# A change to a kernel

A Trainium2 kernel in raw Bass. Each change is traced through the code before it is run; then its result is given, and at the end why.

## The inputs

From the reference program:

~~~python
D_MODEL = 1024
BATCH = 1
SEQ = 512
DEPTH = 1
N_META = 16
BLOCK_Q = 128
EPS = 1e-6
NEG_INF = -1e30
SSM_WIDTH = D_MODEL // 2
SSM_GROUP = 16
SSM_GROUPS = SSM_WIDTH // SSM_GROUP
SSM_STATE = 64
DT_MIN = 1e-3
DT_MAX = 1e-1
ATT_HEADS = 4
QK_DIM = 64
V_DIM = 2 * QK_DIM
ATT_WIDTH = ATT_HEADS * V_DIM
QK_COLS = ATT_HEADS * 2 * QK_DIM
IN_COLS = SSM_WIDTH + 2 * QK_COLS + ATT_WIDTH + 2 * D_MODEL
SPLITS = (SSM_WIDTH,
          SSM_WIDTH + QK_COLS,
          SSM_WIDTH + 2 * QK_COLS,
          SSM_WIDTH + 2 * QK_COLS + ATT_WIDTH,
          SSM_WIDTH + 2 * QK_COLS + ATT_WIDTH + D_MODEL)
D_FF = ((8 * D_MODEL // 3 + 127) // 128) * 128
CONV_W = 3
DEPTH_2 = 2
CHUNK = 64
D_MIX = D_MODEL
GROUP_W = D_MIX // 4
NORM_EPS = 1e-6
MASK_VALUE = -1e30
GATE_FLOOR = 1e-20
A_KERNEL = 31
B_HEADS = 4
B_DK = GROUP_W // B_HEADS
B_DV = GROUP_W // B_HEADS
C_HEADS = 4
C_HEADDIM = GROUP_W // C_HEADS
C_GROUPS = 2
C_STATE = 128
C_CONV = 4
D_HEADS = 4
D_Q_RANK = 256
def setup_inputs(seed=0):
    out = dict(first_inputs(seed))
    for name, value in second_inputs(seed + 1).items():
        if name != "x":
            out[name + "_2"] = value
    return out
def setup_inputs(seed=0):
    import zlib
    import numpy as np
    out = dict(_drawn_inputs(seed))
    spreads = {}
    factors = {'ssm_a_re': 8.0,
     'ssm_a_im': 2.803,
     'ssm_log_dt': 2.808,
     'ssm_b_re': 3.942,
     'ssm_b_im': 3.935,
     'ssm_c_re': 3.981,
     'ssm_c_im': 3.941,
     'ssm_glu_b': 8.0,
     'q_norm_g': 4.218,
     'k_norm_g': 4.335,
     'subln_g': 3.981,
     'conv_b': 6.959,
     'post_norm_g_2': 3.042,
     'a_dw_b_2': 4.817,
     'a_ln_g_2': 8.0,
     'a_ln_b_2': 8.0,
     'a_pw_b_2': 5.95,
     'b_norm_g_2': 6.365,
     'c_norm_g_2': 3.848,
     'd_qa_g_2': 8.0,
     'd_kva_g_2': 8.0}
    for name, (base, spread) in spreads.items():
        noise = np.random.default_rng([zlib.crc32(name.encode()), seed]).standard_normal(out[name].shape)
        drawn = base * np.exp(spread * noise) if base else spread * noise
        out[name] = jnp.asarray(drawn.astype(out[name].dtype))
    for name, factor in factors.items():
        out[name] = (out[name] * factor).astype(out[name].dtype)
    return out
~~~

## The kernel

This version passes the check below. Parts that the changes do not touch are left out, as marked.

~~~python
from contextlib import ExitStack
import numpy as np
import concourse.bass as bass
from concourse import mybir
F32 = mybir.dt.float32
I32 = mybir.dt.int32
ACT = mybir.ActivationFunctionType
ALU = mybir.AluOpType
AX = mybir.AxisListType
P = 128
D = 1024
KD = D // P
NMETA = 16
SEQ = 512
T = SEQ + NMETA
H = T // 2
WSLOTS = 4
# ... lines 18 to 20 left out
LAYERS = 2
NPROJ = 28
# ... lines 23 to 28 stand in the diff
NSC = 17712
NB4 = T // 4
# ... lines 31 to 36 left out
CONSTS = [("ident", P), ("ones", P), ("pair64", P), ("mult", 28), ("lvl", 256), ("dist", T), ("mlamask", SEQ), ("causal", P),
          ("negslope", HEADS + 1), ("invf", 1), ("sgn", 1), ("sel4", 4 * P), ("keep", SEQ), ("fold", NMETA)]
def columns(table):
    at, out = 0, {}
# ... lines 41 to 47 left out
PHASE1 = ["u0", "u1", "u2", "u3", "q0", "q1", "nq0", "q2", "nq1", "q3", "nq2", "k0", "nq3", "tr0", "tr1", "tr2", "tr3",
          "k1", "nk0", "km", "none", "x0r", "x0i", "x1r", "x1i", "x2r", "x2i", "x3r", "x3i", "k2", "nk1", "k3", "nk2"]
BANK = {name: i % 4 for i, name in enumerate(PHASE1)}
BANK |= {"km": 1, "k1": 3, "nk2": 2, "nk3": 3, "y0": 0, "y1": 3, "y2": 3, "y3": 3}
# ... lines 52 to 70 left out
EARLY = (WO + 1, 1)
# ... lines 72 to 82 left out
    def __call__(self, name, add=1):
# ... lines 84 to 87 left out
def build(nc, a, out):
    with ExitStack() as ctx:
        def sb(name, shape, dt=F32):
            return ctx.enter_context(nc.sbuf_tensor(name, shape, dt))
        SEMS = {}
# ... lines 93 to 95 left out
        PS = [ctx.enter_context(nc.psum_tensor(f"PS{p}", [P, 2, 512], F32)) for p in range(4)]
# ... lines 97 to 101 left out
        for p in range(4):
            sem(f"act_full{p}")
            sem(f"dve_full{p}")
            sem(f"free{p}")
        for k in range(KD):
            sem(f"x_in{k}")
# ... lines 108 to 114 stand in the diff
                     "o_root", "o_norm", "glu_th", "ys_ready", "mix_ready", "h_ready", "ffc", "ffg", "hid_done", "small_in",
                     "b_tok", "a_sq", "gate_th", "c_th", "c_x", "c_acb", "c_cme", "d_root", "d_qe", "d_trig_arg", "d_trig", "d_q",
                     "d_sc", "d_ex", "d_wt", "y_sq", "pos_in", "a_act", "a_dve", "a_mul", "b_act", "b_dve", "b_mul",
                     "b_zero", "c_act", "c_dve", "c_in", "c_mul", "c_tok", "d_misc", "d_mul", "d_tok", "d_tr", "g_used",
                     "par2_in", "w2_free", "x1_ready", "x2", "y_done", "dt_ready", "sq_sum", "y_sum", "sa_ready", "tb_ready", "snap", "ff_p", "ff_u", "n_read", "g_snap", "g_read", "g_c", "g_t"):
            sem(name)
        ring = sb("ring", [P, WSLOTS, 1024])
        X = sb("X", [P, KD, T])
        HN = sb("HN", [P, KD, T])
        R = sb("R", [P, T])
        PJ = sb("PJ", [P, NPROJ, T])
# ... lines 126 to 129 left out
        def c(name, lo=0, n=None, rows=P):
            s, e = CC[name]
            return cst[0:rows, s + lo:e if n is None else s + lo + n]
        def v1(name, k=0, n=1):
            return par1[:, V1[name][0] + k:V1[name][0] + k + n]
        at = [0]
        def cut(n, *shape):
            s = at[0]
            at[0] += n
            assert at[0] <= NSC, at[0]
            v = SC[:, s:s + n]
            if len(shape) == 2:
                v = v.rearrange("p (a b) -> p a b", a=shape[0])
            if len(shape) == 3:
                v = v.rearrange("p (a b c) -> p a b c", a=shape[0], b=shape[1])
            return v
# ... lines 146 to 167 left out
        PHASES = [(PH[:, 0, 0, :], PH[:, 0, 1, :]), (PH[:, 1, 0, :], PH[:, 1, 1, :]), (PX, V2F[:, 1024:1024 + T])]
        PHASES.append(PHASES[0])
        gate_room = PJ[:].rearrange("p a b -> p (a b)")[:, 12 * T:28 * T]
# ... lines 171 to 175 left out
        RT = X
        at[0] = 0
        SX = cut(3 * 2 * T, 3, 2, T)
        WC = cut(2 * T, 2, T)
        JK = cut(P)
        WT = cut(5 * P, 5, P)
        OR = cut(HEADS * 5 * P, HEADS * 5, P)
# ... lines 183 to 191 stand in the diff
        junk = sb("junk", [P, 8])
        at[0] = 0
        JK2 = cut(T)
        at[0] = 0
        TH = cut(4 * T, 4, T)
        at[0] = 0
# ... lines 198 to 202 left out
        SA = cut(2 * 4 * 512, 2, 4, 512)
        TB = cut(4 * 4 * 257, 4, 4, 257)
        at[0] = 13374
        SN = cut(2 * 2 * 257, 2, 2, 257)
# ... lines 207 to 209 left out
        at[0] = 2 * 514
        UW = cut(4 * 257, 4, 257)
        at[0] = at_bv
        D3B = cut(7 * 256, 7, 256)
        D24B = TB.rearrange("p a b c -> p (a b c)")
        D24A = PJ[:].rearrange("p a b -> p (a b)")[:, NFF * SEQ:NFF * SEQ + 3072].rearrange("p (x a b) -> p x a b", x=3, a=4)
        hid = PJ[:].rearrange("p a b -> p (a b)")[:, 0:NFF * SEQ].rearrange("p (a b) -> p a b", a=NFF)
        FIRST2 = hid[:, NFF - 1, 0:257]
        KH = NFF // 2
# ... lines 219 to 235 left out
        at[0] = 0
# ... lines 237 to 268 left out
        KRR = R[:, 0:SEQ]
        AC4 = R[0:4, 0:SEQ]
# ... lines 271 to 276 left out
        HNY = HN[:, :, 0:SEQ]
# ... lines 278 to 285 left out
        QR = PJ2[:, 20:24, :]
        KF = PJ2[:, 24:28, :]
# ... lines 288 to 299 stand in the diff
        @block.sync
        def _(sp):
            n = Tally("sp", sp, SEMS)
            head = 3 * P + 28
            sp.dma_start(cst[:, 0:head], a["cst"][:, 0:head]).then_inc(SEMS["ones_in"], 16)
            sp.dma_start(par1[:, :], a["par1"]).then_inc(SEMS["par_in"], 16)
            w = a["wst"]
            def load(k):
                if k >= WSLOTS:
                    sp.wait_ge(*n(f"w_free{k % WSLOTS}"))
                sp.dma_start(ring[:, k % WSLOTS, :], w[k]).then_inc(SEMS[f"w_ready{k % WSLOTS}"], 16)
            n.base["w_free3"] = 1
            def x_half(h):
                for t in range(0, KD, 2):
                    sp.dma_start(X[:, t:t + 2, HX[h]], a["xT"][t:t + 2, :, HX[h]].rearrange("a p c -> p a c"))                        .then_inc(SEMS[f"x_in{4 * h + t // 2}"], 16)
# ... lines 315 to 320 left out
            sp.dma_start(cst[:, head:], a["cst"][:, head:]).then_inc(SEMS["cst_in"], 16)
# ... lines 322 to 324 left out
            for t in range(KD):
                sp.dma_start(X[:, t, :], a["xT"][t]).then_inc(SEMS["x_again"], 16)
# ... lines 327 to 334 left out
        def _(pe):
# ... lines 336 to 339 left out
            def put(p, counted=True):
                pe.wait_ge(*n.now(f"free{p}"))
                if counted:
                    n.base[f"free{p}"] = n.base.get(f"free{p}", 0) + 1
# ... lines 344 to 347 left out
            def norm_sum(h):
                if h == 0:
                    put(0, False)
                for k in (0, 1, 2, 3, KD - 1):
# ... lines 352 to 356 left out
                    ins = mm(PS[0][:, h, 0:H], c("ones"), HN[:, k, HX[h]], start=(k == 0), stop=(k == KD - 1))
# ... lines 358 to 362 left out
            pe.wait_ge(SEMS["ones_in"], 16)
            def proj_half(j, h):
                p = BANK[f"u{j}"]
                if h == 0:
                    slot(j)
                    put(p)
                for b in range(KD):
                    if j == 0:
                        chunk_in(b)
                    ins = mm(PS[p][:, h, 0:H], ring[:, j, b * P:b * P + P], HN[:, b, HX[h]], start=(b == 0), stop=(b == KD - 1))
                    if h == 1 and b == 0:
# ... lines 374 to 385 stand in the diff
                ins.then_inc(SEMS[f"act_full{p}"], 1)
            def sumsq(name):
# ... lines 388 to 395 stand in the diff
            def s5_out(a):
                p = BANK[f"y{a}"]
                pe.wait_ge(*n("s5_s"))
                put(p)
# ... lines 400 to 409 left out
            proj_half(2, 0)
# ... lines 411 to 419 stand in the diff
            pe.wait_ge(*n("bb_raw"))
            pe.wait_ge(*n("bb"))
            for g in range(4):
                p = BANK[f"tr{g}"]
                put(p)
                for x in range(8):
                    ins = nc.tensor.transpose(ps(p)[:, x * P:x * P + P], BB[:, g // 2, 8 * (g % 2) + x, :], c("ident"))
# ... lines 427 to 429 left out
            p = BANK["km"]
            put(p)
# ... lines 432 to 437 left out
            proj(9, BANK["k1"])
            sumsq("nk0")
            pe.wait_ge(*n("s5_bt"))
            for a_ in range(4):
                for r in range(2):
                    p = BANK[f"x{a_}{'ri'[r]}"]
# ... lines 444 to 456 left out
            def meta(b0):
# ... lines 458 to 461 left out
                if b0:
                    ins.then_inc(SEMS["v_part"], 1)
            for b in range(KD):
# ... lines 465 to 468 left out
                for t in range(1, 5):
                    q0 = TILES[t][0]
                    if (b, t) == (0, 4):
                        put(2)
                    ins = mm(PS[t // 2][:, t % 2, :], HN[:, b, q0:q0 + P],
                             ring[:, b // 2, (b % 2) * 512:(b % 2) * 512 + 512], start=(b == 0), stop=(b == KD - 1))
# ... lines 475 to 483 left out
                    s5_out({1: 1, 4: 2, 6: 3}[b])
# ... lines 485 to 493 stand in the diff
                sa, sv = (2 + 2 * i) % 4, (3 + 2 * i) % 4
                s_ = GS[:, i % 2]
                left = (ring[:, sa, 0:512], ring[:, sa, 512:1024], s_[:, 1], s_[:, 0], s_[:, 3], s_[:, 2], ring[:, sv, 512:1024])[x]
                right = (glo[0], ghi[0], GT4[:, 1], GT4[:, 0], ghi[1], GT4[:, 2], GT4[:, 3])[x]
# ... lines 498 to 506 left out
                if at > 1:
                    old = GATES[at - 2]
                    if old in GSNAP:
                        pe.wait_ge(SEMS["g_snap"], GSNAP[old])
# ... lines 511 to 517 stand in the diff
            def place(p):
# ... lines 519 to 543 stand in the diff
                    k0 = TILES[b][0]
                    o = PS[0][:, 0, (b - 1) * P:(b - 1) * P + rows] if b else PS[3][:, 1, 0:rows]
# ... lines 546 to 552 stand in the diff
                    ins = mm(PS[1][0:rows, 0, 0:P], WT[:, b, 0:rows], V[:, b, bass.ds(h * P, P)],
                             start=(b == 0), stop=(b == t))
                ins.then_inc(SEMS["act_full1"], 1)
            n("wt_ready", 2)
            pe.wait_ge(SEMS["cst_in"], 16)
# ... lines 558 to 560 left out
            put(0, False)
            put(1, False)
# ... lines 563 to 588 left out
            pe.wait_ge(SEMS["g_snap"], len(GSNAP))
            pe.wait_ge(SEMS["g_read"], len(GREAD))
            pe.wait_ge(*n("ys_gelu"))
            for m in range(4):
# ... lines 593 to 602 stand in the diff
                        if h == 0 and b == 1 and m == 0:
                            freed(ins, 2)
                ins.then_inc(SEMS[f"act_full{m}"], 1)
            pe.wait_ge(*n("o_norm"))
# ... lines 607 to 613 stand in the diff
            for i in range(2):
                for k in range(WSLOTS):
                    s = (2 + k) % 4
                    slot(s)
# ... lines 618 to 629 stand in the diff
                        ins.then_inc(SEMS[f"dve_full{p}"], 1)
            n.base["sq_ready"] += 12
# ... lines 632 to 634 left out
            def bank_free(at):
                assert at == done[0]
                done[0] += 1
                if at < 8:
                    if at % 2 == 0:
                        put(at // 2, False)
# ... lines 641 to 648 left out
            half = [slice(14 + 257 * h, 271 + 257 * h) for h in range(2)]
            def product(i, x):
# ... lines 651 to 653 left out
                left = (ring[:, sa, 0:512], ring[:, sa, 512:1024], s_[:, 1], s_[:, 0], s_[:, 3], s_[:, 2], ring[:, sv, 512:1024])[x]
                rows = PJ[:, 12:20, :] if i < WO else HN[:, :, :]
                lo, hi = ([rows[:, r:r + 4, q] for q in half] for r in (0, 4))
                right = (lo[0], hi[0], TB[:, 1], TB[:, 0], hi[1], TB[:, 2], TB[:, 3])[x]
# ... lines 658 to 711 left out
            def down(g, xs):
# ... lines 713 to 723 left out
                for m in sorted({m for m, _ in steps}):
                    for x in xs:
                        if x == 2 and m == steps[0][0]:
                            pe.wait_ge(*n("sa_ready"))
                        for q in range(4):
                            if steps[q][0] != m:
                                continue
                            b, w0 = steps[q][1], q * P
                            left = (ring[:, sa, w0:w0 + P], ring[:, sa, 512 + w0:512 + w0 + P], SA[:, j % 2, 1, w0:w0 + P],
                                    SA[:, j % 2, 0, w0:w0 + P], SA[:, j % 2, 3, w0:w0 + P], SA[:, j % 2, 2, w0:w0 + P],
                                    ring[:, sv, 512 + w0:512 + w0 + P])[x]
                            right = (hid[:, b, 0:256], hid[:, KH + b, 0:256], hid_t(1, b, 1)[:, 0], hid_t(0, b, 1)[:, 0],
# ... lines 736 to 754 left out
            for l in range(LAYERS):
# ... lines 756 to 829 left out
                def b_diag():
                    pe.wait_ge(*n("b_mul"))
                    for cc in range(2):
                        take(6 + cc)
                        mm(bank(6 + cc), c("pair64"), MB[:, cc, :], start=True, stop=True).then_inc(SEMS[f"bd{6 + cc}"], 1)
# ... lines 835 to 891 left out
                def b_sums():
                    pe.wait_ge(*n("b_tok"))
                    for cc in range(2):
                        take(4 + cc)
                        mm(bank(4 + cc), c("pair64"), SQB[:, cc, :], start=True, stop=True).then_inc(SEMS[f"ba{4 + cc}"], 1)
# ... lines 897 to 1173 left out
        def _(act):
# ... lines 1175 to 1181 left out
            act.wait_ge(SEMS["eps_ready"], 1)
            def log_exp():
                nc.scalar.preload_act_table_set("natural_log_exp_and_others")
            def norm(src, ready, nb=2, width=H):
                log_exp()
                for k in range(KD):
                    ready(k)
                    af(HN[:, k, 0:nb * width], src[:, k, :], ACT.Square).then_inc(SEMS["sq_ready"], 1)
                root(nb, width)
            def root(nb=2, width=H):
                act.wait_ge(*n("act_full0"))
                step(af(R[:, 0:nb * width].rearrange("p (a b) -> p a b", a=nb), PS[0][:, 0:nb, 0:width], ACT.Ln,
                        bias=epsc[:, 0:1], scale=1.0 / D))
                af(R[:, 0:nb * width], R[:, 0:nb * width], ACT.Exp, scale=-0.5).then_inc(SEMS["rms_root"], 1)
            log_exp()
            act.wait_ge(SEMS["par_in"], 16)
            af(s5c[:, 0, :], par1[:, V1["ldt"][0]:V1["ldt"][1]], ACT.Exp).then_inc(SEMS["s5_dt"], 1)
            for h, q in enumerate(HX):
                for k in range(KD):
                    act.wait_ge(SEMS[f"x_in{4 * h + k // 2}"], 16)
                    af(HN[:, k, q], X[:, k, q], ACT.Square).then_inc(SEMS["sq_ready"], 1)
                act.wait_ge(*n("act_full0"))
                step(af(R[:, q], PS[0][:, h, 0:H], ACT.Ln, bias=epsc[:, 0:1], scale=1.0 / D))
                af(R[:, q], R[:, q], ACT.Exp, scale=-0.5).then_inc(SEMS["rms_root"], 1)
            act.wait_ge(*n("trig_arg"))
            af(MG[:, :, :], MG[:, :, :], ACT.Exp)
            af(lamc[:, 2:4], lamc[:, 0:2], ACT.Exp)
# ... lines 1209 to 1211 left out
            af(DK.rearrange("p a (i n) -> p a i n", i=4),
               MG[:, :, 4].rearrange("p (i a) -> p a i", a=4).unsqueeze(3).broadcast_to([P, 4, 4, NB4]),
               ACT.Copy).then_inc(SEMS["dk"], 1)
            log_exp()
# ... lines 1216 to 1231 stand in the diff
            evac1("u0", 0)
            evac1("u1", 1)
            act.wait_ge(SEMS["s5_in"], 16)
            for r in range(2):
                ins = af(BB[:, r, :, 0:32], RAW[:, r, :, :], ACT.Copy)
# ... lines 1237 to 1241 left out
            evac1("q0", 4)
# ... lines 1243 to 1252 left out
            for g in range(4):
                p = BANK[f"tr{g}"]
                act.wait_ge(*n(f"act_full{p}"))
                af(SBT[:, g // 2, 8 * (g % 2):8 * (g % 2) + 8, :].rearrange("p k n -> p (k n)"), ps(p), ACT.Copy)\
                    .then_inc(SEMS[f"free{p}"], 1)
# ... lines 1258 to 1265 left out
            ins.then_inc(SEMS[f"free{p}"], 1)
# ... lines 1267 to 1270 left out
            for a_ in range(4):
                for r in range(2):
                    p = BANK[f"x{a_}{'ri'[r]}"]
                    act.wait_ge(*n(f"act_full{p}"))
                    af(two(XS[:, a_, r, :]), halves(p), ACT.Copy).then_inc(SEMS[f"free{p}"], 1)
                mark("s5_x")
            def s5_y_done(a):
                act.wait_ge(*n(f"act_full{BANK[f'y{a}']}"))
                act.sem_inc(SEMS["s5_s_free"], 1)
            def s5_y(a):
# ... lines 1281 to 1284 left out
                ins.then_inc(SEMS[f"free{p}"], 1)
# ... lines 1286 to 1298 left out
            act.wait_ge(*n("v_zero"))
            act.wait_ge(*n("s5_ph_free", 3))
            act.wait_ge(*n("v_part"))
            af(V[:, 0, :], PS[0][:, 0, :], ACT.Copy).then_inc(SEMS["v_fold"], 1)
            for t in range(1, 5):
                if t in (1, 2, 4):
                    act.wait_ge(*n(f"act_full{t // 2}"))
                ins = af(V[:, t, :], PS[t // 2][:, t % 2, :], ACT.Copy)
                if t in (1, 3):
                    ins.then_inc(SEMS[f"free{t // 2}"], 1)
            act.wait_ge(*n("v_part"))
            af(V[0:NMETA, 0, :], PS[2][0:NMETA, 1, :], ACT.Copy).then_inc(SEMS["free2"], 1)
            mark("v_ready")
# ... lines 1312 to 1339 stand in the diff
                    col = 2 * (t % 3) + j
# ... lines 1341 to 1353 stand in the diff
                af(OR[0:rows, h * 5 + t, :], PS[1][0:rows, 0, 0:P], ACT.Copy, scale=rs).then_inc(SEMS["free1"], 1)
# ... lines 1355 to 1388 left out
            step(af(st[:, OS:OS + 5 * HEADS], st[:, OS:OS + 5 * HEADS], ACT.Ln, bias=epsc[:, 0:1], scale=1.0 / P))
# ... lines 1390 to 1399 stand in the diff
            half = [slice(14 + 257 * h, 271 + 257 * h) for h in range(2)]
            def square(k, q):
                act.wait_ge(*n("h_ready"))
                af(HN[:, k, q], X[:, k, q], ACT.Square).then_inc(SEMS["sq_ready"], 1)
            def half_rms(h):
                b, q = AT["n", h] % 8, half[h]
                act.wait_ge(*n("act_full0"))
                af(R[:, q], PS[b // 2][:, b % 2, 0:257], ACT.Ln, bias=epsc[:, 0:1], scale=1.0 / D).then_inc(SEMS["n_read"], 1)
                step(act.drain())
                af(R[:, q], R[:, q], ACT.Exp, scale=-0.5).then_inc(SEMS["rms_root"], 1)
            def gelu():
                act.wait_ge(*n("ffc"))
                af(GL[:, :], CV[:, :], ACT.Gelu_apprx_tanh).then_inc(SEMS["ffg"], 1)
            def kept(i, x):
                at = AT[i, x]
                act.wait_ge(SEMS["ff_p"], DONE[i, x])
                dst = FIRST2 if (i, x) == EARLY else SN[:, i % 2, x // 3]
                af(dst, PS[at % 8 // 2][:, at % 2, 0:257], ACT.Copy, scale=0.5 if i < WO else 1.0)\
                    .then_inc(SEMS["snap"], 1)
            both = slice(14, T)
# ... lines 1420 to 1458 left out
            def full(b):
# ... lines 1460 to 1462 left out
            for l in range(LAYERS):
# ... lines 1464 to 1510 left out
                def c_tanh(m):
                    act.wait_ge(*n("c_dve"))
                    af(PJ2[:, 10 + m, :], CX[:, m % 3, :], ACT.Tanh).then_inc(SEMS["c_th"], 1)
                def first_square(k, q):
                    act.wait_ge(*n("x1_ready"))
                    af(HN[:, k, q], XK[:, k, q], ACT.Square).then_inc(SEMS["sq_ready"], 1)
                def first_root(q):
# ... lines 1518 to 1520 left out
                    af(R[:, q], R[:, q], ACT.Exp, scale=-0.5).then_inc(SEMS["rms_root"], 1)
# ... lines 1522 to 1549 left out
                af(RD[:, :, :], RD[:, :, :], ACT.Exp, scale=-0.5).then_inc(SEMS["d_root"], 1)
# ... lines 1551 to 1556 left out
                af(R[0:4, 0:SEQ], R[0:4, 0:SEQ], ACT.Ln, bias=epsc[0:4, 2:3]).then_inc(SEMS["c_act"], 1)
# ... lines 1558 to 1561 left out
                af(LB[:, 4:6], LB[:, 4:6], ACT.Tanh, scale=0.5).then_inc(SEMS["b_act"], 1)
# ... lines 1563 to 1581 left out
                for h in range(HEADS):
# ... lines 1583 to 1593 left out
                    if h == 2:
                        act.wait_ge(*n("a_dve"))
                        af(SQA[:, :, :], CA[:, :, :], ACT.Square).then_inc(SEMS["a_sq"], 1)
# ... lines 1597 to 1609 left out
                    if h == 2:
# ... lines 1611 to 1614 left out
                        af(RA, RA, ACT.Exp, scale=-0.5).then_inc(SEMS["a_act"], 1)
# ... lines 1616 to 1636 left out
                    if h == 2:
                        c_tanh(1)
                        act.wait_ge(*n("a_dve"))
                        af(SQA[:, :, :], CA[:, :, :], ACT.Tanh, scale=0.5).then_inc(SEMS["a_act"], 1)
# ... lines 1641 to 1663 left out
                af(WCOL[:, :, :], WCOL[:, :, :], ACT.Exp).then_inc(SEMS["c_act"], 1)
# ... lines 1665 to 1667 left out
                af(DD[:, :, :], DD[:, :, :], ACT.Exp).then_inc(SEMS["c_act"], 1)
                act.wait_ge(*n("b_dve"))
                af(SQB[:, :, :], ACC[:, :, :], ACT.Square).then_inc(SEMS["b_tok"], 1)
# ... lines 1671 to 1677 left out
                af(RB[:, :, :], RB[:, :, :], ACT.Exp, scale=-0.5).then_inc(SEMS["b_act"], 1)
# ... lines 1679 to 1684 left out
                af(SQC[:, :, :], YC[:, :, :], ACT.Square).then_inc(SEMS["c_tok"], 1)
# ... lines 1686 to 1689 left out
                af(RC[:, :, :], RC[:, :, :], ACT.Exp, scale=-0.5).then_inc(SEMS["c_act"], 1)
# ... lines 1691 to 1693 left out
                def evac_y(i, q, w=256):
                    full(i % 2)
                    af(PJ2[:, i, q], bank(i % 2)[:, 0:w], ACT.Square).then_inc(SEMS["y_sq"], 1)
                    released(af(HNY[:, i, q], bank(i % 2)[:, 0:w], ACT.Copy), i % 2)
                def half_root(b, q):
# ... lines 1699 to 1701 left out
                    af(R[:, q], R[:, q], ACT.Exp, scale=-0.5).then_inc(SEMS["rms_root"], 1)
                def squares(k0, q):
                    for k in range(k0, k0 + 4):
                        act.wait_ge(*n("x2"))
                        af(HN[:, k, q], XK[:, k, q], ACT.Square).then_inc(SEMS["sq_ready"], 1)
# ... lines 1707 to 1732 left out
        def _(pool):
# ... lines 1734 to 1748 left out
            for a_ in range(4):
# ... lines 1750 to 1759 left out
                if a_ == 2:
# ... lines 1761 to 1767 left out
                    nc.gpsimd.memset(V[:, 0, :], 0.0).then_inc(SEMS["v_zero"], 1)
# ... lines 1769 to 1798 left out
        def _(dve):
# ... lines 1800 to 1802 left out
            def link(ins):
                ins.then_inc(SEMS["dve_step"], 1)
                dve.wait_ge(*n("dve_step"))
# ... lines 1806 to 1814 left out
            v.memset(junk[:, :], 0.0).then_inc(SEMS["eps_ready"], 1)
            for p in range(4):
                dve.sem_inc(SEMS[f"free{p}"], 1)
            dve.wait_ge(SEMS["par_in"], 16)
# ... lines 1819 to 1828 left out
            dve.wait_ge(SEMS["ones_in"], 16)
            dve.wait_ge(SEMS["s5_dt"], 1)
# ... lines 1831 to 1850 left out
            def norm_half(h):
# ... lines 1852 to 1854 left out
                for k in range(KD):
                    stt(HN[:, k, HX[h]], X[:, k, HX[h]], v1("g1", k), R[:, HX[h]], ALU.mult, ALU.mult).then_inc(SEMS["hn_ready"], 1)
# ... lines 1857 to 1917 left out
            post("cc")
# ... lines 1919 to 1925 stand in the diff
                pr, pi = PHASES[a_]
# ... lines 1927 to 1956 left out
            dve.wait_ge(*n("v_ready"))
# ... lines 1958 to 1964 stand in the diff
                for j in range(2):
                    dve.wait_ge(*n(f"dve_full{2 + j}"))
                    if j == 0 and keys > 512:
                        far = c("dist", SEQ - P + NMETA - q0 + 512, 16, rows).unsqueeze(1).broadcast_to([rows, 2, 16])
                        stt(SX[0:rows, t % 3, :, 512:keys], far, slope,
                            PS[2][0:rows, 1, 0:32].rearrange("p (j k) -> p j k", j=2), ALU.mult, ALU.add)
                    stt(SX[0:rows, t % 3, j, 0:main], c("dist", SEQ - P + NMETA - q0, main, rows), slope,
                        PS[2 + j][0:rows, 0, 0:main], ALU.mult, ALU.add).then_inc(SEMS[f"free{2 + j}"], 1)
                join()
                col = MX + 2 * (t % 3)
# ... lines 1975 to 1981 stand in the diff
                link(v.reciprocal(st[0:rows, rc_:rc_ + 2], st[0:rows, o:o + 2]))
# ... lines 1983 to 1985 left out
                    dve.wait_ge(*n("wt_ready", 2 if t == 0 else 1))
# ... lines 1987 to 1993 stand in the diff
                sa, sv = k % WSLOTS, (k + 1) % WSLOTS
# ... lines 1995 to 1997 left out
                a11, a12 = ring[:, sa, 0:512], ring[:, sa, 512:1024]
                a21, a22 = ring[:, sv, 0:512], ring[:, sv, 512:1024]
# ... lines 2000 to 2007 left out
            def gate_out(i, x):
                at = 7 * i + x
# ... lines 2010 to 2016 stand in the diff
                    dve.wait_ge(SEMS["g_snap"], GSNAP[i, 0])
                    tt(chunk[0][:, gate_cols[0]], s1, full, ALU.add).then_inc(SEMS["g_read"], 1)
                if x == 2:
                    tt(u2, s1, full, ALU.add).then_inc(SEMS["g_read"], 1)
                    join()
                if x == 4:
                    dve.wait_ge(SEMS["g_snap"], GSNAP[i, 3])
                    link(tt(u4, u2, s5, ALU.add))
                    tt(chunk[0][:, gate_cols[1]], u4, full, ALU.add).then_inc(SEMS["g_read"], 1)
                    mark("g_c")
                if x == 5:
                    tt(u3, u2, full, ALU.add).then_inc(SEMS["g_read"], 1)
                    join()
                    tt(chunk[1][:, gate_cols[1]], u3, s5, ALU.add)
                if x == 6:
                    tt(chunk[1][:, gate_cols[0]], u3, full, ALU.add).then_inc(SEMS["g_read"], 1)
# ... lines 2033 to 2073 left out
            o = st[:, OS:OS + 5 * HEADS]
            tt(OR[:, :, :], OR[:, :, :], o.unsqueeze(2).broadcast_to([P, 5 * HEADS, P]), ALU.mult).then_inc(SEMS["o_norm"], 1)
# ... lines 2076 to 2082 stand in the diff
                sa, sv = k % WSLOTS, (k + 1) % WSLOTS
                for k_ in (k, k + 1):
                    dve.wait_ge(SEMS[f"w_ready{k_ % WSLOTS}"], 16 * (k_ // WSLOTS + 1))
                a11, a12 = ring[:, sa, 0:512], ring[:, sa, 512:1024]
                a21, a22 = ring[:, sv, 0:512], ring[:, sv, 512:1024]
# ... lines 2088 to 2093 left out
            half = [slice(14 + 257 * h, 271 + 257 * h) for h in range(2)]
# ... lines 2095 to 2102 left out
                post("tb_ready")
            mlo, mhi = quarters(PJ[:, 12:20, :])
# ... lines 2105 to 2116 stand in the diff
                    post("tb_ready")
                if m == 6:
# ... lines 2119 to 2130 left out
            def out_first(i):
                x0, (u2, _) = X[:, 2 * i, half[0]], kept_sums(i)
# ... lines 2133 to 2305 left out
            def first_norm(q):
                dve.wait_ge(*n("rms_root"))
                for k in range(KD):
                    stt(HN[:, k, q], XK[:, k, q], v2(0, "pre", k), R[:, q], ALU.mult, ALU.mult).then_inc(SEMS["hn_ready"], 1)
# ... lines 2310 to 2337 left out
            for l in range(LAYERS):
# ... lines 2339 to 2345 left out
                stt(R[0:4, 0:SEQ], DT4, -1.0, DT4, ALU.mult, ALU.max).then_inc(SEMS["c_dve"], 1)
# ... lines 2347 to 2667 left out
                def half_norm(q):
                    dve.wait_ge(*n("rms_root"))
                    for k in range(KD):
                        stt(HN[:, k, q], XK[:, k, q], v2(l + 1, "pre", k), R[:, q], ALU.mult, ALU.mult).then_inc(SEMS["hn_ready"], 1)
# ... lines 2672 to 2691 left out
    at = 0
# ... lines 2693 to 2698 left out
def layout(x):
# ... lines 2700 to 2718 left out
    for l in range(LAYERS):
        w2 = f["w_in_2"][l]
        two = lambda o: [chunks(w2, s) for s in slices(o, 2)]
# ... lines 2722 to 2748 left out
    def cols(v):
        return v.reshape(-1, P).T
    z["par1"] = table(VEC1, {
        "g1": cols(f["norm1_g"][0]), "qg": np.tile(f["q_norm_g"][0], 2)[:, None], "kg": np.tile(f["k_norm_g"][0], 2)[:, None],
# ... lines 2753 to 2813 left out
~~~

## The check

Each version is built for the chip and then run in the instruction-level simulator with its race detector on. The run must end, and the outputs must be finite and agree with the reference within bounds. A version can fail by a data race, a semaphore race, a deadlock, NaN or inf, wrong values, a read of memory that it has not written, or a refusal by the build. The simulator fills memory that was never written with NaN and refuses most reads of bytes that still belong to an earlier tile.

## Change 1, to the kernel above

~~~diff
--- before.py
+++ after.py
@@ -23,6 +23,8 @@
 HEADS = 4
 LAM_INIT = 0.8 - 0.6
 TILES = [(0, NMETA)] + [(NMETA + P * i, P) for i in range(4)]
+T0 = NMETA - 2
+QTILES = [(T0, 2)] + TILES[1:]
 LAG = 16
 NBLK = SEQ // LAG
 TAPS = 31
@@ -108,7 +110,7 @@
         for k in range(WSLOTS):
             sem(f"w_ready{k}")
             sem(f"w_free{k}")
-        for name in ("par_in", "cst_in", "sc_far", "g_p", "ones_in", "eps_ready", "v_zero", "v_ready", "v_part", "o_turned", "v_fold", "s5_dt", "ys_gelu",
+        for name in ("par_in", "cst_in", "g_p", "ones_in", "eps_ready", "v_zero", "v_ready", "v_part", "o_turned", "v_fold", "s5_dt", "ys_gelu",
                      "out_done", "dve_step", "act_step", "pool_step", "sq_ready", "rms_root", "hn_ready", "s5_x", "s5_ph",
                      "s5_ph_free", "s5_s", "s5_s_free", "s5_y", "trig_arg", "trig", "s5_in", "bb_raw", "bb", "cc", "s5_bt", "dk",
                      "toep_z", "toep_k", "toep", "x_again", "qk_sq", "qk_root", "qk_n", "sc_ready", "ex_ready", "w_comb", "wt_ready",
@@ -183,9 +185,9 @@
         st = cut(68)
         MX, SM, RC5, RA5, OS = 0, 6, 12, 22, 28
         GS = cut(2 * 4 * 512, 2, 4, 512)
-        GN = cut(2 * 2 * H, 2, 2, H)
-        GU = cut(3 * H, 3, H)
-        GT4 = X[:].rearrange("p a b -> p (a b)").rearrange("p (x k n) -> p x k n", x=4, k=4)
+        GN = cut(2 * 2 * 257, 2, 2, 257)
+        GU = cut(3 * 257, 3, 257)
+        GT4 = X[:].rearrange("p a b -> p (a b)").rearrange("p (x k n) -> p x k n", x=4, k=4)[:, :, :, 0:257]
         lamc = sb("lamc", [P, 8])
         glub2 = sb("glub2", [P, 4])
         epsc = sb("epsc", [P, 4])
@@ -288,12 +290,15 @@
         rr = slice(64, QKR)
         HF = [slice(0, 256), slice(256, 512)]
         HX = [slice(0, H), slice(H, T)]
+        HQ = [slice(T0 + 257 * h, T0 + 257 * h + 257) for h in range(2)]
         def bank(b):
             return PS[b // 2][:, b % 2, :]
         def ps(p):
             return PS[p][:].rearrange("p a b -> p (a b)")
         def halves(p, rows=P):
             return PS[p][0:rows, :, 0:H]
+        def halves2(p):
+            return PS[p][:, :, 0:257]
         def two(ap):
             return ap.rearrange("p (a b) -> p a b", a=2)
         block = ctx.enter_context(nc.Block())
@@ -374,12 +379,12 @@
                         freed(ins, (j - 1) % 4)
                 if h == 1:
                     ins.then_inc(SEMS[f"act_full{p}"], 1)
-            def proj(k, p):
+            def proj(k, p, cols=HX):
                 slot(k % 4)
                 put(p)
-                for h in range(2):
+                for h, q in enumerate(cols):
                     for b in range(KD):
-                        ins = mm(PS[p][:, h, 0:H], ring[:, k % 4, b * P:b * P + P], HN[:, b, h * H:h * H + H],
+                        ins = mm(PS[p][:, h, 0:q.stop - q.start], ring[:, k % 4, b * P:b * P + P], HN[:, b, q],
                                  start=(b == 0), stop=(b == KD - 1))
                         if h == 0 and b == 0:
                             freed(ins, (k - 1) % 4)
@@ -388,8 +393,8 @@
                 p = BANK[name]
                 pe.wait_ge(*n("qk_sq"))
                 put(p)
-                for h in range(2):
-                    ins = mm(PS[p][:, h, 0:H], c("pair64"), R[:, h * H:h * H + H], start=True, stop=True)
+                for h, q in enumerate(HQ if name[1] == "q" else HX):
+                    ins = mm(PS[p][:, h, 0:q.stop - q.start], c("pair64"), R[:, q], start=True, stop=True)
                 ins.then_inc(SEMS[f"act_full{p}"], 1)
             def cols132(p, i):
                 return PS[p][:, i // 2, (i % 2) * NB4:(i % 2) * NB4 + NB4]
@@ -411,9 +416,9 @@
             proj_half(3, 0)
             for j in range(4):
                 proj_half(j, 1)
-            proj(4, BANK["q0"])
+            proj(4, BANK["q0"], HQ)
             for j in (1, 2, 3):
-                proj(4 + j, BANK[f"q{j}"])
+                proj(4 + j, BANK[f"q{j}"], HQ)
                 sumsq(f"nq{j - 1}")
             proj(8, BANK["k0"])
             sumsq("nq3")
@@ -485,9 +490,9 @@
             pe.wait_ge(SEMS["cst_in"], 16)
             pe.wait_ge(*n("v_fold"))
             mm(PS[2][0:NMETA, 1, :], c("fold"), V[:, 0, :], start=True, stop=True).then_inc(SEMS["v_part"], 1)
-            proj(16, 0)
-            proj(17, 1)
-            gate_cols = [slice(0, H), slice(H, T)]
+            proj(16, 0, HQ)
+            proj(17, 1, HQ)
+            gate_cols = HQ
             glo, ghi = ([HN[:, r:r + 4, q] for q in gate_cols] for r in (0, 4))
             def gate_product(i, x):
                 at = 7 * i + x
@@ -511,7 +516,7 @@
                     else:
                         pe.wait_ge(SEMS["g_read"], GREAD[old])
                 for b in range(4):
-                    ins = mm(PS[at % 2][:, 1, 0:H], left[:, b * P:b * P + P], right[:, b, :], start=(b == 0), stop=(b == 3))
+                    ins = mm(PS[at % 2][:, 1, 0:257], left[:, b * P:b * P + P], right[:, b, :], start=(b == 0), stop=(b == 3))
                     if over:
                         freed(ins, over.pop(0))
                 ins.then_inc(SEMS["g_p"], 1)
@@ -519,25 +524,25 @@
                 for i, x in PLACES[p]:
                     gate_product(i, x)
             def score(head, t):
-                q0, rows = TILES[t]
+                q0, rows = QTILES[t]
                 keys = q0 + rows
                 q = [PJ[64 * j:64 * j + 64, 4 + head, q0:q0 + rows] for j in range(2)]
                 kk = [PJ[64 * j:64 * j + 64, 8 + head, :] for j in range(2)]
                 main = [PS[2 + j][0:rows, 0, 0:min(keys, 512)] for j in range(2)]
                 far = [PS[2][0:rows, 1, 16 * j:16 * j + 16] for j in range(2)]
                 put(2)
-                ins = mm(main[0], q[0], kk[0][:, 0:min(keys, 512)], start=True, stop=True)
                 if keys > 512:
-                    mm(far[0], q[0], kk[0][:, 512:keys], start=True, stop=True).then_inc(SEMS["sc_far"], 1)
-                else:
-                    ins.then_inc(SEMS["dve_full2"], 1)
+                    mm(far[0], q[0], kk[0][:, 512:keys], start=True, stop=True)
+                    put(3)
+                    mm(main[1], q[1], kk[1][:, 0:512], start=True, stop=True).then_inc(SEMS["dve_full3"], 1)
+                    mm(main[0], q[0], kk[0][:, 0:512], start=True, stop=True)
+                    mm(far[1], q[1], kk[1][:, 512:keys], start=True, stop=True).then_inc(SEMS["dve_full2"], 1)
+                    return
+                mm(main[0], q[0], kk[0][:, 0:keys], start=True, stop=True).then_inc(SEMS["dve_full2"], 1)
                 put(3)
-                mm(main[1], q[1], kk[1][:, 0:min(keys, 512)], start=True, stop=True).then_inc(SEMS["dve_full3"], 1)
-                if keys > 512:
-                    pe.wait_ge(*n("sc_far"))
-                    mm(far[1], q[1], kk[1][:, 512:keys], start=True, stop=True).then_inc(SEMS["dve_full2"], 1)
+                mm(main[1], q[1], kk[1][:, 0:keys], start=True, stop=True).then_inc(SEMS["dve_full3"], 1)
             def turn(t):
-                q0, rows = TILES[t]
+                q0, rows = QTILES[t]
                 pe.wait_ge(*n("w_comb"))
                 put(0, False)
                 for b in range(t + 1):
@@ -546,7 +551,7 @@
                     ins = nc.tensor.transpose(o, WC[0:rows, t % 2, k0:k0 + P], c("ident", 0, rows, rows))
                 ins.then_inc(SEMS["act_full0"], 1)
             def weigh(h, t):
-                q0, rows = TILES[t]
+                q0, rows = QTILES[t]
                 pe.wait_ge(*n("wt_ready"))
                 put(1)
                 for b in range(t + 1):
@@ -593,10 +598,10 @@
                 if m % 2 == 0:
                     slot(m // 2)
                 put(m, False)
-                for h in range(2):
+                for h, q in enumerate(HQ):
                     for b in range(4):
                         w0 = (m % 2) * 512 + b * P
-                        ins = mm(PS[m][:, h, 0:H], ring[:, m // 2, w0:w0 + P], PJ[:, b, h * H:h * H + H],
+                        ins = mm(PS[m][:, h, 0:257], ring[:, m // 2, w0:w0 + P], PJ[:, b, q],
                                  start=(b == 0), stop=(b == 3))
                         if h == 0 and b == 0 and m % 2 == 0:
                             freed(ins, (m // 2 - 1) % 4)
@@ -607,7 +612,7 @@
             for h in range(HEADS):
                 pe.wait_ge(*n("glu_th"))
                 put(h)
-                for t, (q0, rows) in enumerate(TILES):
+                for t, (q0, rows) in enumerate(QTILES):
                     ins = nc.tensor.transpose(ps(h)[:, t * P:t * P + rows], OR[0:rows, h * 5 + t, :], c("ident", 0, rows, rows))
                 ins.then_inc(SEMS[f"act_full{h}"], 1)
             pe.wait_ge(*n("ys_ready"))
@@ -618,12 +623,12 @@
                     for x in range(2):
                         p = 2 * (k % 2) + x
                         put(p)
-                        for h in range(2):
+                        for h, q in enumerate(HQ):
                             for b in range(4):
-                                src = PJ[:, (8 + b) if x == 0 else (4 + b), h * H:h * H + H]
+                                src = PJ[:, (8 + b) if x == 0 else (4 + b), q]
                                 if i == 0 and k == 0 and x == 1 and h == 0:
                                     pe.wait_ge(*n("o_turned"))
-                                ins = mm(PS[p][:, h, 0:H], ring[:, s, (4 * x + b) * P:(4 * x + b) * P + P], src,
+                                ins = mm(PS[p][:, h, 0:257], ring[:, s, (4 * x + b) * P:(4 * x + b) * P + P], src,
                                          start=(b == 0), stop=(b == 3))
                                 if x == 0 and h == 0 and b == 0:
                                     freed(ins, (s - 1) % 4)
@@ -1216,16 +1221,22 @@
             def evac1(name, dst):
                 p = BANK[name]
                 act.wait_ge(*n(f"act_full{p}"))
-                af(two(PJ[:, dst, :]), halves(p), ACT.Copy).then_inc(SEMS[f"free{p}"], 1)
+                if name[0] == "q":
+                    af(two(PJ[:, dst, T0:T]), halves2(p), ACT.Copy).then_inc(SEMS[f"free{p}"], 1)
+                else:
+                    af(two(PJ[:, dst, :]), halves(p), ACT.Copy).then_inc(SEMS[f"free{p}"], 1)
             def square(dst):
                 step(act.drain())
-                af(R[:, :], PJ[:, dst, :], ACT.Square).then_inc(SEMS["qk_sq"], 1)
+                q = slice(T0 if dst < 8 else 0, T)
+                af(R[:, q], PJ[:, dst, q], ACT.Square).then_inc(SEMS["qk_sq"], 1)
             def sqroot(name, j):
                 p = BANK[name]
                 act.wait_ge(*n(f"act_full{p}"))
-                af(two(RT[:, j, :]), halves(p), ACT.Ln, bias=epsc[:, 0:1], scale=1.0 / 64).then_inc(SEMS[f"free{p}"], 1)
+                q = slice(T0 if j < 4 else 0, T)
+                af(two(RT[:, j, q]), halves2(p) if j < 4 else halves(p), ACT.Ln, bias=epsc[:, 0:1], scale=1.0 / 64)\
+                    .then_inc(SEMS[f"free{p}"], 1)
                 step(act.drain())
-                af(RT[:, j, :], RT[:, j, :], ACT.Exp, scale=-0.5).then_inc(SEMS["qk_root"], 1)
+                af(RT[:, j, q], RT[:, j, q], ACT.Exp, scale=-0.5).then_inc(SEMS["qk_root"], 1)
             def blocks4(a):
                 for s_ in range(4):
                     af(SU[32 * s_:32 * s_ + 32, a, :, :], PJ[32 * a:32 * a + 32, 0:4, 3 - s_::4], ACT.Copy)
@@ -1312,28 +1323,28 @@
             s5_y(3)
             act.wait_ge(*n("qk_n"))
             step(act.drain())
-            af(PJ[:, 0:4, :], PJ[:, 0:4, :], ACT.Gelu_apprx_tanh).then_inc(SEMS["ys_gelu"], 1)
+            af(PJ[:, 0:4, T0:T], PJ[:, 0:4, T0:T], ACT.Gelu_apprx_tanh).then_inc(SEMS["ys_gelu"], 1)
             for k in range(2):
                 act.wait_ge(*n(f"act_full{k}"))
-                af(two(PJ[:, 12 + k, :]), halves(k), ACT.Tanh, scale=0.5).then_inc(SEMS[f"free{k}"], 1)
+                af(two(PJ[:, 12 + k, T0:T]), halves2(k), ACT.Tanh, scale=0.5).then_inc(SEMS[f"free{k}"], 1)
             def gate_kept(p):
                 for i, x in PLACES[p]:
                     if x in (0, 3):
                         at = 7 * i + x
                         act.wait_ge(SEMS["g_p"], at + 1)
-                        af(GN[:, i % 2, x // 3], PS[at % 2][:, 1, 0:H], ACT.Copy).then_inc(SEMS["g_snap"], 1)
+                        af(GN[:, i % 2, x // 3], PS[at % 2][:, 1, 0:257], ACT.Copy).then_inc(SEMS["g_snap"], 1)
             def gate_tanh(p):
                 for i, x in PLACES[p]:
                     if x in (4, 6):
                         k = 14 + 2 * i + (x == 6)
                         act.wait_ge(*n("g_c"))
-                        af(PJ[:, k, :], PJ[:, k, :], ACT.Tanh, scale=0.5)
+                        af(PJ[:, k, T0:T], PJ[:, k, T0:T], ACT.Tanh, scale=0.5)
             def gate(p):
                 gate_kept(p)
                 if p:
                     gate_tanh(p - 1)
             def exps(t):
-                q0, rows = TILES[t]
+                q0, rows = QTILES[t]
                 act.wait_ge(*n("sc_ready"))
                 for j in range(2):
                     x = SX[0:rows, t % 3, j, 0:q0 + rows]
@@ -1341,13 +1352,13 @@
                     af(x, x, ACT.Exp, bias=st[0:rows, MX + col:MX + col + 1], accum_out=st[0:rows, SM + col:SM + col + 1])
                 mark("ex_ready")
             def turned(t):
-                q0, rows = TILES[t]
+                q0, rows = QTILES[t]
                 act.wait_ge(*n("act_full0"))
                 if t:
                     af(WT[:, 1:t + 1, 0:rows], PS[0][:, 0, 0:t * P].rearrange("p (a b) -> p a b", b=P)[:, :, 0:rows], ACT.Copy)
                 af(WT[0:NMETA, 0, 0:rows], PS[3][0:NMETA, 1, 0:rows], ACT.Copy).then_inc(SEMS["wt_ready"], 1)
             def weighed(h, t):
-                q0, rows = TILES[t]
+                q0, rows = QTILES[t]
                 act.wait_ge(*n("act_full1"))
                 rs = st[0:rows, RC5 + 2 * t:RC5 + 2 * t + 1]
                 af(JK[0:rows, 0:P], PS[1][0:rows, 0, 0:P], ACT.Square, scale=rs, accum_out=st[0:rows, bass.ds(h * 5 + (OS + t), 1)])
@@ -1390,10 +1401,10 @@
             af(st[:, OS:OS + 5 * HEADS], st[:, OS:OS + 5 * HEADS], ACT.Exp, scale=-0.5).then_inc(SEMS["o_root"], 1)
             for m in range(4):
                 act.wait_ge(*n(f"act_full{m}"))
-                af(two(TH[:, m, :]), halves(m), ACT.Tanh, scale=0.5, bias=glub2[:, m:m + 1]).then_inc(SEMS["glu_th"], 1)
+                af(two(TH[:, m, T0:T]), halves2(m), ACT.Tanh, scale=0.5, bias=glub2[:, m:m + 1]).then_inc(SEMS["glu_th"], 1)
             for h in range(HEADS):
                 act.wait_ge(*n(f"act_full{h}"))
-                af(PJ[:, h + 4, 0:NMETA], ps(h)[:, 0:NMETA], ACT.Copy, scale=lamc[:, 6:7])
+                af(PJ[:, h + 4, T0:NMETA], ps(h)[:, 0:NMETA - T0], ACT.Copy, scale=lamc[:, 6:7])
                 af(PJ[:, h + 4, NMETA:T], ps(h)[:, P:P + SEQ], ACT.Copy, scale=lamc[:, 6:7]).then_inc(SEMS[f"free{h}"], 1)
                 mark("o_turned")
             log_exp()
@@ -1919,7 +1930,8 @@
             def qk_norm(j):
                 dve.wait_ge(*n("qk_root"))
                 gain = lamc[:, 5:6] if j < 4 else v1("kg")
-                link(stt(PJ[:, 4 + j, :], PJ[:, 4 + j, :], gain, RT[:, j, :], ALU.mult, ALU.mult))
+                q = slice(T0 if j < 4 else 0, T)
+                link(stt(PJ[:, 4 + j, q], PJ[:, 4 + j, q], gain, RT[:, j, q], ALU.mult, ALU.mult))
             for j in range(4):
                 qk_norm(j)
             for a_ in range(4):
@@ -1958,7 +1970,7 @@
             neglam = lamc[:, 4:5]
             dve.wait_ge(SEMS["cst_in"], 16)
             def scores(h, t):
-                q0, rows = TILES[t]
+                q0, rows = QTILES[t]
                 keys = q0 + rows
                 slope = cst[0:rows, bass.ds(h + CC["negslope"][0], 1)]
                 main = min(keys, 512)
@@ -1975,7 +1987,7 @@
                 v.tensor_reduce(st[0:rows, col:col + 2], SX[0:rows, t % 3, :, 0:keys], AX.X, ALU.max,
                                 negate=True).then_inc(SEMS["sc_ready"], 1)
             def combine(t):
-                q0, rows = TILES[t]
+                q0, rows = QTILES[t]
                 keys = q0 + rows
                 dve.wait_ge(*n("ex_ready"))
                 o, rc_ = SM + 2 * (t % 3), RC5 + 2 * t
@@ -1987,7 +1999,7 @@
                 stt(WC[0:rows, t % 2, 0:keys], SX[0:rows, t % 3, 1, 0:keys], st[0:rows, RA5:RA5 + 1],
                     SX[0:rows, t % 3, 0, 0:keys], ALU.mult, ALU.add).then_inc(SEMS["w_comb"], 1)
                 dve.wait_ge(*n("w_comb"))
-            gate_cols = [slice(0, H), slice(H, T)]
+            gate_cols = HQ
             glo, ghi = ([HN[:, r:r + 4, q] for q in gate_cols] for r in (0, 4))
             def gate_sums(i, late):
                 k = 18 + 2 * i
@@ -2010,7 +2022,7 @@
                 chunk = [PJ[:, 14 + 2 * i + m, :] for m in range(2)]
                 u2, u3, u4 = GU[:, 0], GU[:, 1], GU[:, 2]
                 s1, s5 = GN[:, i % 2, 0], GN[:, i % 2, 1]
-                full = PS[at % 2][:, 1, 0:H]
+                full = PS[at % 2][:, 1, 0:257]
                 if x not in (0, 3):
                     dve.wait_ge(SEMS["g_p"], at + 1)
                 if x == 1:
@@ -2076,7 +2088,7 @@
             dve.wait_ge(*n("o_norm"))
             for m in range(4):
                 dve.wait_ge(*n("glu_th"))
-                ins = stt(PJ[:, 8 + m, :], TH[:, m, :], 1.0, PJ[:, m, :], ALU.add, ALU.mult)
+                ins = stt(PJ[:, 8 + m, T0:T], TH[:, m, T0:T], 1.0, PJ[:, m, T0:T], ALU.add, ALU.mult)
             ins.then_inc(SEMS["ys_ready"], 1)
             def sums(i):
                 k = FF0 + 2 * (i - WO)
@@ -2105,12 +2117,12 @@
             for m in range(KD):
                 p = 2 * (m % 2)
                 dve.wait_ge(*n(f"dve_full{p}"))
-                g = two(PJ[:, m + 12, :])
-                stt(g, g, 1.0, halves(p), ALU.add, ALU.mult).then_inc(SEMS[f"free{p}"], 1)
+                g = two(PJ[:, m + 12, T0:T])
+                stt(g, g, 1.0, halves2(p), ALU.add, ALU.mult).then_inc(SEMS[f"free{p}"], 1)
                 dve.wait_ge(*n(f"dve_full{p + 1}"))
-                stt(two(JK2[:, :]), two(PJ[:, m + 20, :]), 1.0, halves(p + 1), ALU.add, ALU.mult).then_inc(SEMS[f"free{p + 1}"], 1)
+                stt(two(JK2[:, T0:T]), two(PJ[:, m + 20, T0:T]), 1.0, halves2(p + 1), ALU.add, ALU.mult).then_inc(SEMS[f"free{p + 1}"], 1)
                 join()
-                link(stt(PJ[:, m + 12, :], PJ[:, m + 12, :], 0.5, JK2[:, :], ALU.mult, ALU.add))
+                link(stt(PJ[:, m + 12, T0:T], PJ[:, m + 12, T0:T], 0.5, JK2[:, T0:T], ALU.mult, ALU.add))
                 if m == 3:
                     post("mix_ready")
                     link(tt(TB[:, 0], mlo[1], mlo[0], ALU.subtract))
~~~

### Trace

1. Hunks in order.
 - Constants: adds `T0` = 14 and `QTILES`, whose first tile is (14, 2).
 - Semaphores: `sc_far` leaves the name list.
 - Scratch: `GN`, `GU` and `GT4` go from H = 264 to 257 columns; `GT4` is a slice of X.
 - Helpers: `HQ` = 14:271 and 271:528; `halves2` is `PS[p][:, :, 0:257]`.
 - PE: `proj` takes `cols`; `sumsq` picks HQ or HX; q0 to q3 and proj 16, 17 use HQ; gate products are 257 wide.
 - PE attention: `score` is reordered; `turn` and `weigh` use QTILES.
 - PE output: the GLU, the OR transposes and the mix use HQ/QTILES.
 - ACT: `evac1`, `square`, `sqroot`, gelu, tanh, gate copies, `exps`, `turned`, `weighed`, TH and the turned copy move to T0.
 - DVE: `qk_norm`, `scores`, `combine`, gates, ys and the mix move to T0.

2. Widths. T − T0 = 528 − 14 = 514 = 2·257. `two(PJ[:, dst, T0:T])` therefore splits into (2, 257), the shape of `halves2`. A 257-column fp32 output takes 1028 bytes of a 2048-byte bank, and the Trainium skill's PSUM page allows up to 512 fp32 columns. `GN` shrinks from 1056 to 1028 and `GU` from 792 to 771, so no space grows. X holds 8·528 = 4224 = 4·4·264 elements per partition. `GT4[:, x]` is [P, 4, 257] with a row step of 264, inside X. `glo` and `ghi` are [P, 4, 257] from HN, so the operands of the seven products agree.

3. Q path. `proj(4, BANK["q0"], HQ)` writes `PS[p][:, h, 0:257]` for h = 0, 1. `evac1("q0", 4)` has `name[0] == "q"` and fills PJ tile 4, columns 14:528. `square` for dst 4 to 7 writes R[:, 14:528]. `sumsq("nq0")` has `name[1] == "q"` and reads exactly HQ. `sqroot` with j < 4 writes RT[:, j, 14:528], and `qk_norm` with j < 4 reads that range. For K, "nk0" has `name[1]` "k", dst is 8 or more and j is 4 or more, so all three choose the full 528. The evacuation calls for q1 to q3 are left out, but the names in `PHASE1` are "q1" to "q3". Each write covers the next read.

4. Who still reads columns 0:14 of the narrowed tiles? `score` reads q from q0 ≥ 14. The GLU reads `PJ[:, b, q]` over HQ, after gelu over T0:T. The mix reads tiles 4 to 7 and 8 to 11 over HQ. Tile 4+h is written at T0:NMETA (2 columns) from `ps(h)[:, 0:2]`, then at NMETA:T. Tiles 8 to 11 are written at T0:T by the `glu_th` loop. Gate tiles 12 and 13 are written at T0:T by tanh. Tiles 14 onward are written through `gate_cols[0]` and `gate_cols[1]`, which together make 14:528, and `gate_tanh` covers 14:528. The mix writes PJ 12 to 19 and JK2 at T0:T. The next reader takes `half`, 14:271 and 271:528, the same ranges as HQ. `quarters` is left out; TB's 257 columns agree with `half`.

5. Tile 0 in `scores`. q0 = 14, rows = 2, keys = 16. The dist slice starts at 512 − 128 + 16 − 14 = 386 and ends at 402, inside 528. A table by query minus key at column start + k gives p − col + 400: at k = 0, p = 0 this is 14, the right distance. With the old q0 = 0 the start was 400, giving the same formula. Key 15 for p = 0 lands at column 401, one past the diagonal, as it did for row 0 key 1 before. Mask and bias hold. For t = 4, q0 is 400: start 0, far start 512, unchanged.

6. Partially filled rows. `OR[:, :, :]` is multiplied over all 128 partitions, and `st[:, OS:...]` goes through Ln over all 128. Tile 0 now writes rows 0:2 instead of 0:16. Are rows 2 to 15 ever initialised? Whatever fills rows 16 to 127 is left out. The passing version already reads rows 16 to 31 of these columns without `weighed` having written them. A fill starting exactly at row 16 would be needed to exclude rows 2 to 15, and nothing printed does that. Even stale or NaN rows stay in their own partitions: the transposes take `OR[0:rows, ...]` with a 2x2 identity, so only rows 0 and 1 reach PJ. A small doubt remains.

7. `turn`, `weigh` at t = 0. The transpose takes `WC[0:2, 0, 0:128]`, a subset of the former rows. ACT copies `PS[3][0:16, 1, 0:2]` into `WT[0:16, 0, 0:2]`, and `weigh` reads `WT[:, 0, 0:2]`. WT's rows beyond 16 come from setup outside the diff, over at least these columns. Keys remain in TILES through `k0 = TILES[b][0]`. The output is `PS[1][0:2, 0, 0:P]`, matching `weighed`.

8. `score` semaphores. For t < 4: put(2), main[0] with +1 `dve_full2`, put(3), main[1] with +1 `dve_full3`. For t = 4: far[0] without an increment, put(3), main[1] with +1 `dve_full3`, main[0], far[1] with +1 `dve_full2`. One increment per semaphore per tile, as DVE expects. DVE waits `dve_full2` first, then reads both far columns and main[0], all complete because far[1] is last and matmuls complete in program order by the TensorE page. It adds `free2`, waits `dve_full3`, and adds `free3`. `put(3)` needs only `free3` of the previous tile, which does not depend on far[1], so there is no cycle. The only `sc_far` increment and wait are both removed.

9. PSUM collision. far[0] uses q[0] on partitions 0:64 and far[1] uses q[1] on 64:128: different row tiles, both into PS[2] bank 1. The PSUM page warns that different row tiles may not access one bank at the same time. Does anything replace `sc_far`? The order is far[0] (low rows), main[1] (high), main[0] (low), far[1] (high). main[0] occupies the same rows as far[0], so it streams after it, and main[1] streams 512 columns on the rows that far[1] needs. The TensorE page states that matmuls start and end in program order; far[1] starts after main[0] has started and queues behind main[1] on its own rows. far[0]'s 16 columns are therefore written out before far[1] begins. The neighbours use other banks: main[1] is in PS[3] bank 0, main[0] in PS[2] bank 0. far[1]'s `start=True` clears bits only, and far[0]'s data stays. On the hardware's order this closes; whether the detector credits that chain is the remaining risk.

10. Gates and overlays. `gate_out` uses `full` of 257 with GN and GU of 257. `g_p`, `g_read` and `g_snap` counts are untouched. GT4 and RT both lie in X as before, with narrower ranges. TH and JK2 are subsets of their former ranges, so no new overlap appears.

11. Weighing. Shapes, ranges and counts agree, and every narrowed write covers its printed reads. The riskiest access is far[1] in PS[2] bank 1 without `sc_far`; it is closed by `mm(main[0], q[0], kk[0][:, 0:512], ...)` standing between, with matmuls in order. Lesser doubts are the unwritten rows 2 to 15 of OR and st. The forecast is a pass, with a bank conflict as the likeliest alternative.

Verdict before the run: it passes the check (chance of passing: 82 in 100).

### Result

The version failed with a data race.

~~~text
PsumBankConflict: PSUM bank conflict (core 0): PE WRITE(PS2) and the earlier PE WRITE(PS2) both use PSUM bank 5, partitions 0-31, and nothing orders them: the earlier instruction is PE instruction #476 and engine PE is only synchronized with PE instructions through #464. PSUM collision: two Tensor Engine matmuls from different row tiles (stationary operands at SBUF partitions 0 and 64, tiling mode 64x128) write the same PSUM bank quadrant (partitions 0-127 and 0-127) without ordering. The PE array runs different row tiles of one tiling mode concurrently; on trn2 this is NRT error 1004 (PSUM_COLLISION) at 4 or more fp32 columns per matmul and silently wrong sums at 1-2 columns.
Prior Instruction I-1094 :  PE Matmult wait:S[free2]>=15 out=[dt.float32@PS2_set+512:[[1024, 128], [1, 16]]] in=[dt.float32@PJ_set+4736:[[14784, 64], [1, 16]], dt.float32@PJ_set+2512:[[14784, 64], [1, 128]]] start_tensor_calc=True stop_tensor_calc=True tile_size=(64, 128) tile_position=(0, 0) 
Current Instruction I-1098 :  PE Matmult out=[dt.float32@PS2_set+528:[[1024, 128], [1, 16]]] in=[dt.float32@PJ_set+950912:[[14784, 64], [1, 16]], dt.float32@PJ_set+948688:[[14784, 64], [1, 128]]] start_tensor_calc=True stop_tensor_calc=True tile_size=(64, 128) tile_position=(64, 0)  update:S[dve_full2]++1
~~~

## Trying a fix

Step 9 named this pair but credited queue order: #476 is `far[0]`, I-1098 is `far[1]`, in bank 5 from row tiles 0 and 64, with PE synchronized only through #464. Deleting `sc_far` did it. A repair needs `far[0]`'s completion awaited before `far[1]`; the new matmul order can stay.

~~~diff
--- before.py
+++ after.py
@@ -111,5 +111,5 @@
             sem(f"w_ready{k}")
             sem(f"w_free{k}")
-        for name in ("par_in", "cst_in", "g_p", "ones_in", "eps_ready", "v_zero", "v_ready", "v_part", "o_turned", "v_fold", "s5_dt", "ys_gelu",
+        for name in ("par_in", "cst_in", "sc_far", "g_p", "ones_in", "eps_ready", "v_zero", "v_ready", "v_part", "o_turned", "v_fold", "s5_dt", "ys_gelu",
                      "out_done", "dve_step", "act_step", "pool_step", "sq_ready", "rms_root", "hn_ready", "s5_x", "s5_ph",
                      "s5_ph_free", "s5_s", "s5_s_free", "s5_y", "trig_arg", "trig", "s5_in", "bb_raw", "bb", "cc", "s5_bt", "dk",
@@ -533,8 +533,9 @@
                 put(2)
                 if keys > 512:
-                    mm(far[0], q[0], kk[0][:, 512:keys], start=True, stop=True)
+                    mm(far[0], q[0], kk[0][:, 512:keys], start=True, stop=True).then_inc(SEMS["sc_far"], 1)
                     put(3)
                     mm(main[1], q[1], kk[1][:, 0:512], start=True, stop=True).then_inc(SEMS["dve_full3"], 1)
                     mm(main[0], q[0], kk[0][:, 0:512], start=True, stop=True)
+                    pe.wait_ge(*n("sc_far"))
                     mm(far[1], q[1], kk[1][:, 512:keys], start=True, stop=True).then_inc(SEMS["dve_full2"], 1)
                     return
~~~

The increment sits on `far[0]` itself, so the wait before `far[1]` sees its write completed. Each long tile makes one increment and one wait, as in the passing version, and `far[0]` depends on nothing behind that wait, so no deadlock arises. One semaphore returns to the earlier total. The remaining risk is a later fault hidden by this stop, such as rows 2 to 15 of `OR` and `st`, or a left-out reader of narrowed columns. Chance of passing: 85 in 100.

The patched version passed the check.

The run confirms that waiting on `far[0]` before `far[1]` removes the conflict, and that no other fault stopped the check; the patched version was not run on a chip. The patch cures the fault: it adds a completion wait between the two writes. It gives up the removal of `sc_far` and any overlap of the two `far` products, and keeps the new matmul order. The try's "A repair needs `far[0]`'s completion awaited before `far[1]`" is too strict: it holds while both products write one bank from different row tiles, and outputs in different banks would also avoid this conflict. The feared rows of `OR` and `st` raised no failure.

## Why change 1 failed

The deciding rule is in the Trainium skill's PSUM page: different row tiles may not access the same PSUM bank at the same time, and software must synchronize them. Before the change, `pe.wait_ge(*n("sc_far"))` did so. `put(3)` does not replace it, since its `free3` comes from an earlier tile.

Unsynchronized, an actual overlap on a chip would give error 1004 at 16 columns. Whether the intervening 512-column products always prevent that was not run.

The trace in hindsight. Step 9 went wrong. It raised the right question, quoted the right warning and then closed it with "far[0]'s 16 columns are therefore written out before far[1] begins". It took ordered starts and ends, plus row occupancy by `main[0]` and `main[1]`, as synchronization. The TensorE page's ordered ends do not order `far[0]`'s last write before `far[1]`'s first: the same page has matmuls in distinct row groups running concurrently. The removed line `pe.wait_ge(*n("sc_far"))` was the only printed wait on `far[0]` between the two products; step 8 records its removal merely as a balanced count. Step 11 repeats the error of step 9 when it calls the access closed by `main[0]` standing between.

Step 5's arithmetic is right: with p − col + 400, row 0 has distance 14 at key 0, and key 15 falls at column 401, one past the diagonal. Its `Mask and bias hold` rests on a `dist` table that is not printed, but the patched version keeps these slices and passes. Step 6's doubt about unwritten rows of `OR` and `st` was not a fault in the run: the patched version, which keeps `QTILES`, passes.

To carry over. When a change drops a wait between two matmuls, or reorders or moves them, and their stationary operands start in different row tiles of one tiling mode while their outputs share a PSUM bank and quadrant, look for a completion wait or an explicit drain between them. Queue order and intervening matmuls in other banks do not stand in for it.
